# A change to a kernel

A Trainium2 kernel in Tile for eight cores. Each change is traced through the code before it is run; then its result is given, and at the end why.

## The inputs

From the reference program:

~~~python
D_MODEL = 2048
BATCH = 1
SEQ = 256
DEPTH = 1
D_MIX = D_MODEL
D_RG = D_MIX // 2
D_S5 = D_MIX - D_RG
RG_HEADS = 16
RG_HEAD_DIM = D_RG // RG_HEADS
RG_CONV_W = 4
RG_C = 8.0
S5_GROUP = 16
S5_GROUPS = D_S5 // S5_GROUP
S5_STATE = 64
DT_MIN = 1e-3
DT_MAX = 1e-1
D_FF = 3 * D_MODEL
FFN_CONV_W = 3
EPS = 1e-6
D_IN = 2 * D_RG + D_S5
kernel_name = "hymba_style_rglru_s5_convffn_block"
_first_inputs = setup_float32
_narrow_inputs = setup_float32
~~~

The reference program's inputs, by name, type and shape, before any split over the cores:

~~~text
x: bfloat16 [1, 256, 2048]
norm1_g: bfloat16 [1, 2048]
w_in: bfloat16 [1, 2048, 3072]
rg_conv_w: bfloat16 [1, 4, 1024]
rg_conv_b: bfloat16 [1, 1024]
rg_wa: bfloat16 [1, 16, 64, 64]
rg_ba: bfloat16 [1, 1024]
rg_wi: bfloat16 [1, 16, 64, 64]
rg_bi: bfloat16 [1, 1024]
rg_lambda: bfloat16 [1, 1024]
s5_log_dt: bfloat16 [1, 64]
s5_a_re: bfloat16 [1, 64, 64]
s5_a_im: bfloat16 [1, 64, 64]
s5_b_re: bfloat16 [1, 64, 64, 16]
s5_b_im: bfloat16 [1, 64, 64, 16]
s5_c_re: bfloat16 [1, 64, 16, 64]
s5_c_im: bfloat16 [1, 64, 16, 64]
s5_d: bfloat16 [1, 1024]
s5_w_glu: bfloat16 [1, 1024, 1024]
s5_b_glu: bfloat16 [1, 1024]
out_norm_rg_g: bfloat16 [1, 1024]
out_norm_s5_g: bfloat16 [1, 1024]
w_out: bfloat16 [1, 2048, 2048]
norm2_g: bfloat16 [1, 2048]
ffn_w_up: bfloat16 [1, 2048, 12288]
ffn_conv_w: bfloat16 [1, 3, 12288]
ffn_conv_b: bfloat16 [1, 12288]
ffn_w_down: bfloat16 [1, 6144, 2048]
final_norm_g: bfloat16 [2048]
~~~

## The kernel

This version passes the check below.

~~~python
import math
import concourse.bass as bass
import concourse.tile as tile
from concourse import mybir
ALL = ("core_a", "core_b", "hbm")
F32 = mybir.dt.float32
BF = mybir.dt.bfloat16
I32 = mybir.dt.int32
ACT = mybir.ActivationFunctionType
ALU = mybir.AluOpType
AX = mybir.AxisListType
L = 4
NC_ = 256 // L
T = 256
EPS = 1e-6
GROUPS = [list(range(8))]
def input_shard_spec():
    return {
        "rg_conv_w": (None, None, ALL),
        "rg_conv_b": (None, ALL),
        "rg_wa": (None, ALL, None, None),
        "rg_ba": (None, ALL),
        "rg_wi": (None, ALL, None, None),
        "rg_bi": (None, ALL),
        "rg_lambda": (None, ALL),
        "s5_log_dt": (None, ALL),
        "s5_a_re": (None, ALL, None),
        "s5_a_im": (None, ALL, None),
        "s5_b_re": (None, ALL, None, None),
        "s5_b_im": (None, ALL, None, None),
        "s5_c_re": (None, ALL, None, None),
        "s5_c_im": (None, ALL, None, None),
        "s5_d": (None, ALL),
        "s5_w_glu": (None, None, ALL),
        "s5_b_glu": (None, ALL),
        "w_out": (None, None, ALL),
        "norm2_g": (None, ALL),
        "ffn_w_down": (None, None, ALL),
        "final_norm_g": (ALL,),
    }
def kernel(tc: tile.TileContext, ins: dict, outs: list) -> None:
    nc = tc.nc
    out = outs[0]
    pid = nc.partition_id()
    V, S, G, PE, SP = nc.vector, nc.scalar, nc.gpsimd, nc.tensor, nc.sync
    def tt(eng, o, a, b, op):
        return eng.tensor_tensor(out=o, in0=a, in1=b, op=op)
    def ts(eng, o, a, s1, s2, op0, op1=None):
        if op1 is None:
            return eng.tensor_scalar(out=o, in0=a, scalar1=s1, scalar2=None, op0=op0)
        return eng.tensor_scalar(out=o, in0=a, scalar1=s1, scalar2=s2, op0=op0, op1=op1)
    def stt(o, a, s, b, op0, op1):
        return V.scalar_tensor_tensor(out=o, in0=a, scalar=s, in1=b, op0=op0, op1=op1)
    with (
        tc.sbuf_pool(name="sb", bufs=1) as sb,
        tc.sbuf_pool(name="wk", bufs=2) as wk,
        tc.sbuf_pool(name="tp2", bufs=6) as tp2,
        tc.sbuf_pool(name="tp1", bufs=7) as tp1,
        tc.psum_pool(name="pb", bufs=1) as pb,
        tc.psum_pool(name="ps", bufs=4) as ps,
    ):
        def st(shape, dt, name):
            return sb.tile(shape, dt, name=name)
        def tg_(shape, dt, tag, name):
            return sb.tile(shape, dt, tag=tag, name=name)
        def f2k(shape, name):
            return tp2.tile(shape, F32, tag="f2k", name=name)
        def f1k(name):
            return tp1.tile([128, 256], F32, tag="f1k", name=name)
        def bank():
            return ps.tile([128, 512], F32, tag="s", name="s")
        def big():
            return pb.tile([128, 4, 512], F32, tag="big", name="big")
        x_sb = tg_([128, 2, 2048], BF, "xf", "x_sb")
        x_src = ins["x"][0].rearrange("(h p) d -> p h d", p=128)
        for c in range(4):
            SP.dma_start(out=x_sb[:, :, c * 512:(c + 1) * 512], in_=x_src[:, :, c * 512:(c + 1) * 512])
        prow = st([128, 128], BF, "prow")
        G.memset(prow[:], 0.0)
        R = {}
        row = 0
        def prm(key, src, n):
            nonlocal row
            R[key] = row
            G.dma_start(out=prow[row:row + n, :], in_=src)
            row += n
        one = lambda k: ins[k][0].rearrange("(n c) -> n c", c=128)
        prm("g1", one("norm1_g"), 16)
        prm("are", ins["s5_a_re"][0].rearrange("(i g) p -> i (g p)", g=2), 4)
        prm("aim", ins["s5_a_im"][0].rearrange("(i g) p -> i (g p)", g=2), 4)
        prm("cw", ins["rg_conv_w"][0], 4)
        prm("cb", one("rg_conv_b"), 1)
        prm("ba", one("rg_ba"), 1)
        prm("bi", one("rg_bi"), 1)
        prm("lam", one("rg_lambda"), 1)
        prm("d", one("s5_d"), 1)
        prm("bg", one("s5_b_glu"), 1)
        prm("grg", one("out_norm_rg_g"), 8)
        prm("gs5", one("out_norm_s5_g"), 8)
        prm("g2", one("norm2_g"), 2)
        R["fw"] = row
        for half in range(2):
            for k in range(3):
                src = ins["ffn_conv_w"][0][k, bass.ds(pid * 768 + half * 6144, 768)]
                G.dma_start(out=prow[row:row + 6, :], in_=src.rearrange("(n c) -> n c", c=128))
                row += 6
        R["fb"] = row
        for half in range(2):
            src = ins["ffn_conv_b"][0][bass.ds(pid * 768 + half * 6144, 768)]
            G.dma_start(out=prow[row:row + 6, :], in_=src.rearrange("(n c) -> n c", c=128))
            row += 6
        ldt = st([4, 2], BF, "ldt")
        G.dma_start(out=ldt[:], in_=ins["s5_log_dt"][0].rearrange("(i g) -> i g", g=2))
        b_sb = st([128, 2, 4, 16], BF, "b_sb")
        c_sb = st([128, 2, 64], BF, "c_sb")
        for r, nm in enumerate(("re", "im")):
            G.dma_start(out=b_sb[:, r], in_=ins["s5_b_" + nm][0].rearrange("(i g) p h -> (g p) i h", g=2))
            G.dma_start(out=c_sb[:, r], in_=ins["s5_c_" + nm][0].rearrange("g h p -> (g h) p"))
        gw = st([128, 2, 128], BF, "gw")
        G.memset(gw[:], 0.0)
        for r, nm in enumerate(("rg_wa", "rg_wi")):
            for h in range(2):
                G.dma_start(out=gw[h * 64:(h + 1) * 64, r, h * 64:(h + 1) * 64], in_=ins[nm][0, h])
        fg = st([128, 256], BF, "fg")
        G.dma_start(out=fg[:], in_=ins["final_norm_g"][:].unsqueeze(0).to_broadcast([128, 256]))
        w_in = tg_([128, 16, 3, 128], BF, "wh", "w_in")
        wi_src = ins["w_in"][0].rearrange("(k p) (s c) -> p k s c", p=128, s=3)
        for c in range(4):
            for s_ in range(3):
                SP.dma_start(out=w_in[:, c * 4:(c + 1) * 4, s_, :],
                             in_=wi_src[:, c * 4:(c + 1) * 4, s_, bass.ds(pid * 128, 128)])
        w_glu = st([128, 8, 128], BF, "w_glu")
        SP.dma_start(out=w_glu[:], in_=ins["s5_w_glu"][0].rearrange("(k p) c -> p k c", p=128))
        w_out = st([128, 16, 256], BF, "w_out")
        SP.dma_start(out=w_out[:], in_=ins["w_out"][0].rearrange("(k p) c -> p k c", p=128))
        w_up = st([128, 16, 2, 768], BF, "w_up")
        wu_src = ins["ffn_w_up"][0].rearrange("(k p) (s c) -> p k s c", p=128, s=2)
        for c in range(4):
            for s_ in range(2):
                SP.dma_start(out=w_up[:, c * 4:(c + 1) * 4, s_, :],
                             in_=wu_src[:, c * 4:(c + 1) * 4, s_, bass.ds(pid * 768, 768)])
        w_dn = st([128, 8, 6, 256], BF, "w_dn")
        wd_src = ins["ffn_w_down"][0].rearrange("(r b p) c -> p r b c", p=128, b=6)
        for c in range(4):
            SP.dma_start(out=w_dn[:, 2 * c:2 * c + 2], in_=wd_src[:, 2 * c:2 * c + 2])
        idf = st([128, 128], F32, "idf")
        G.memset(idf[:], 0.0)
        G.affine_select(out=idf[:], in_=idf[:], compare_op=ALU.not_equal, fill=1.0, base=0,
                        pattern=[[-1, 128]], channel_multiplier=1)
        idb = st([128, 128], BF, "idb")
        V.tensor_copy(out=idb[:], in_=idf[:])
        onesf = st([128, 128], F32, "onesf")
        V.memset(onesf[:], 1.0)
        onesb = st([128, 1], BF, "onesb")
        V.memset(onesb[:], 1.0)
        mhalf = st([128, 2], F32, "mhalf")
        V.memset(mhalf[:], -0.5)
        xT = tg_([128, 16, 256], BF, "xo", "xT")
        ssq = st([128, 4], F32, "ssq")
        xt_ps = big()
        xtv = xt_ps[:].rearrange("p b f -> p (b f)").bitcast(BF).rearrange("p (k t) -> p k t", t=256)
        pT = bank()
        PE.transpose(out=pT[:, 0:64].bitcast(BF), in_=prow[:], identity=idb[:])
        P = st([128, 128], F32, "P")
        V.tensor_copy(out=P[:], in_=pT[:, 0:64].bitcast(BF))
        def pc(key, i=0, n=1):
            return P[:, R[key] + i:R[key] + i + n]
        junk = f2k([128, 512], "junk")[:].bitcast(BF)
        for c in range(4):
            for k in range(4 * c, 4 * c + 4):
                for h in range(2):
                    PE.transpose(out=xtv[:, k, h * 128:(h + 1) * 128], in_=x_sb[:, h, k * 128:(k + 1) * 128],
                                 identity=idb[:])
            tt(V, xT[:, 4 * c:4 * c + 4, :], xtv[:, 4 * c:4 * c + 4, :],
               pc("g1", 4 * c, 4).unsqueeze(2).to_broadcast([128, 4, 256]), ALU.mult)
        for h in range(2):
            for q in range(2):
                S.activation(out=junk, in_=x_sb[:, h, q * 1024:(q + 1) * 1024], func=ACT.Square,
                             accum_out=ssq[:, 2 * h + q:2 * h + q + 1])
        def rstd_bcast(sum2, n, name):
            ms = wk.tile([128, 2], F32, name="ms_" + name)
            ts(V, ms[:], sum2, 1.0 / n, EPS, ALU.mult, ALU.add)
            rs = wk.tile([128, 2], F32, name="rs_" + name)
            tt(G, rs[:], ms[:], mhalf[:], ALU.pow)
            dg = wk.tile([128, 2, 128], F32, tag="dg", name="dg_" + name)
            rb_ps = bank()
            for h in range(2):
                ts(V, dg[:, h], idf[:], rs[:, h:h + 1], None, ALU.mult)
                PE.matmul(out=rb_ps[:, h * 128:(h + 1) * 128], lhsT=onesf[:], rhs=dg[:, h], start=True, stop=True)
            rb = st([128, 256], F32, "rb_" + name)
            V.tensor_copy(out=rb[:], in_=rb_ps[:, 0:256])
            return rb, rs
        ss2 = st([128, 2], F32, "ss2")
        V.tensor_reduce(out=ss2[:], in_=ssq[:].rearrange("p (h q) -> p h q", q=2), axis=AX.X, op=ALU.add)
        rb1, _ = rstd_bcast(ss2[:], 2048, "n1")
        ldx = st([4, 2, 64], BF, "ldx")
        V.tensor_copy(out=ldx[:], in_=ldt[:].unsqueeze(2).to_broadcast([4, 2, 64]))
        ldp = bank()
        PE.transpose(out=ldp[:, 0:2].bitcast(BF), in_=ldx[:].rearrange("p a b -> p (a b)"), identity=idb[0:4, 0:4])
        dt = st([128, 4], F32, "dt")
        S.activation(out=dt[:], in_=ldp[:, 0:2].bitcast(BF), func=ACT.Exp)
        al = st([128, 4], F32, "al")
        S.activation(out=al[:, 0:1], in_=pc("lam"), func=ACT.Abs)
        S.activation(out=al[:, 1:2], in_=al[:, 0:1], func=ACT.Exp, scale=-1.0)
        S.activation(out=al[:, 2:3], in_=al[:, 1:2], func=ACT.Ln, bias=1.0)
        spm = st([128, 4], F32, "spm")
        ts(V, spm[:, 2:3], pc("lam"), -1.0, 0.0, ALU.mult, ALU.max)
        tt(V, spm[:, 3:4], spm[:, 2:3], al[:, 2:3], ALU.add)
        ts(V, spm[:, 0:1], spm[:, 3:4], 4.0, None, ALU.mult)
        ts(V, spm[:, 1:2], spm[:, 3:4], -4.0, None, ALU.mult)
        hb = st([128, 4], F32, "hb")
        for i, k in enumerate(("ba", "bi", "bg")):
            ts(V, hb[:, i:i + 1], pc(k), 0.5, None, ALU.mult)
        KN = NC_ + L + 1
        kv = st([128, KN], F32, "kv")
        G.iota(kv[:, 0:NC_], pattern=[[L, NC_]], base=0, channel_multiplier=0, allow_small_or_imprecise_dtypes=True)
        G.iota(kv[:, NC_:KN], pattern=[[1, L + 1]], base=0, channel_multiplier=0, allow_small_or_imprecise_dtypes=True)
        kx = kv[:, NC_:KN]
        ad = st([128, 2, 4], F32, "ad")
        tt(V, ad[:, 0], pc("are", 0, 4), dt[:], ALU.mult)
        tt(V, ad[:, 1], pc("aim", 0, 4), dt[:], ALU.mult)
        magt = st([128, 4, L + 1], F32, "magt")
        tt(V, magt[:], ad[:, 0].unsqueeze(2).to_broadcast([128, 4, L + 1]),
           kx.unsqueeze(1).to_broadcast([128, 4, L + 1]), ALU.mult)
        mag = st([128, 4, L + 1], F32, "mag")
        S.activation(out=mag[:], in_=magt[:], func=ACT.Exp)
        MAGIC = 12582912.0
        fr = st([128, 3, 4], F32, "fr")
        ts(V, fr[:, 0], ad[:, 1], 1.0 / (2 * math.pi), None, ALU.mult)
        ts(V, fr[:, 1], fr[:, 0], MAGIC, -MAGIC, ALU.add, ALU.add)
        tt(V, fr[:, 2], fr[:, 0], fr[:, 1], ALU.subtract)
        ts(V, fr[:, 2], fr[:, 2], -0.5, 0.5, ALU.max, ALU.min)
        ang = f2k([128, 2, 4, KN], "ang")
        rnd = f2k([128, 2, 4, KN], "rnd")
        tt(V, ang[:, 1], fr[:, 2].unsqueeze(2).to_broadcast([128, 4, KN]),
           kv[:].unsqueeze(1).to_broadcast([128, 4, KN]), ALU.mult)
        ts(V, ang[:, 0], ang[:, 1], 0.25, None, ALU.add)
        ts(V, rnd[:], ang[:], MAGIC, -MAGIC, ALU.add, ALU.add)
        tt(V, ang[:], ang[:], rnd[:], ALU.subtract)
        cs = st([128, 2, 4, KN], F32, "cs")
        S.activation(out=cs[:], in_=ang[:], func=ACT.Sin, scale=6.283185)
        cosc, sinc = cs[:, 0, :, 0:NC_], cs[:, 1, :, 0:NC_]
        Ak = st([128, 2, 4, L + 1], F32, "Ak")
        for r in range(2):
            tt(V, Ak[:, r], cs[:, r, :, NC_:KN], mag[:], ALU.mult)
        rho = st([128, 4, 2, NC_], F32, "rho")
        V.memset(rho[:], 0.0)
        for r in range(2):
            V.tensor_copy(out=rho[:, :, r, 1:NC_], in_=mag[:, :, L:L + 1].to_broadcast([128, 4, NC_ - 1]))
        sm = st([128, 8, 4], F32, "sm")
        are, aim = pc("are", 0, 4), pc("aim", 0, 4)
        tt(V, sm[:, 0], are, are, ALU.mult)
        tt(V, sm[:, 1], aim, aim, ALU.mult)
        tt(V, sm[:, 0], sm[:, 0], sm[:, 1], ALU.add)
        V.reciprocal(out=sm[:, 1], in_=sm[:, 0])
        ts(V, sm[:, 2], Ak[:, 0, :, 1], -1.0, None, ALU.add)
        ni = Ak[:, 1, :, 1]
        tt(V, sm[:, 3], sm[:, 2], are, ALU.mult)
        tt(V, sm[:, 4], ni, aim, ALU.mult)
        tt(V, sm[:, 3], sm[:, 3], sm[:, 4], ALU.add)
        tt(V, sm[:, 5], ni, are, ALU.mult)
        tt(V, sm[:, 6], sm[:, 2], aim, ALU.mult)
        tt(V, sm[:, 5], sm[:, 5], sm[:, 6], ALU.subtract)
        tt(V, sm[:, 3], sm[:, 3], sm[:, 1], ALU.mult)
        tt(V, sm[:, 5], sm[:, 5], sm[:, 1], ALU.mult)
        sre = sm[:, 3].unsqueeze(2).to_broadcast([128, 4, L])
        sim = sm[:, 5].unsqueeze(2).to_broadcast([128, 4, L])
        wt = st([128, 4, 4, L], F32, "wt")
        A0, A1 = Ak[:, 0, :, 0:L], Ak[:, 1, :, 0:L]
        wre, wim = st([128, 4, L], F32, "wre"), st([128, 4, L], F32, "wim")
        tt(V, wt[:, 0], A0, sre, ALU.mult)
        tt(V, wt[:, 1], A1, sim, ALU.mult)
        tt(V, wt[:, 2], A0, sim, ALU.mult)
        tt(V, wt[:, 3], A1, sre, ALU.mult)
        tt(V, wre[:], wt[:, 0], wt[:, 1], ALU.subtract)
        tt(V, wim[:], wt[:, 2], wt[:, 3], ALU.add)
        X = st([128, L, 2, 4, 2, 16], BF, "X")
        G.memset(X[:], 0.0)
        cbx = tg_([128, 3072], F32, "ch", "cbx")
        bx = cbx[:, 2048:3072].rearrange("p (a i j c) -> p a i j c", a=4, i=4, j=L)
        cx = cbx[:, 0:2048].rearrange("p (a i j c) -> p a i j c", a=4, i=4, j=L)
        def bc_b(r):
            return b_sb[:, r].unsqueeze(2).to_broadcast([128, 4, L, 16])
        def bc_w(w):
            return w[:].unsqueeze(3).to_broadcast([128, 4, L, 16])
        tt(V, bx[:, 0], bc_b(0), bc_w(wre), ALU.mult)
        tt(V, bx[:, 1], bc_b(1), bc_w(wim), ALU.mult)
        tt(G, bx[:, 2], bc_b(1), bc_w(wre), ALU.mult)
        tt(G, bx[:, 3], bc_b(0), bc_w(wim), ALU.mult)
        for h in range(2):
            pr = slice(64 * h, 64 * h + 64)
            for r, op in enumerate((ALU.subtract, ALU.add)):
                tt(V if r == 0 else G, X[pr, :, r, :, h, :].rearrange("p t i c -> p i t c"),
                   bx[pr, 2 * r], bx[pr, 2 * r + 1], op)
        wtp = bank()
        wtv = wtp[:].bitcast(BF).rearrange("p (n s) -> p n s", s=128)
        for t_ in range(L):
            for r in range(2):
                PE.transpose(out=wtv[:, 2 * t_ + r, :], in_=X[:, t_, r].rearrange("p i g c -> p (i g c)"),
                             identity=idb[:])
        WT = st([128, 2 * L, 128], BF, "WT")
        V.tensor_copy(out=WT[:], in_=wtv)
        pi = st([128, 1], I32, "pi")
        G.iota(pi[:], pattern=[[0, 1]], base=0, channel_multiplier=1)
        pj = st([128, 2], I32, "pj")
        ts(V, pj[:, 0:1], pi[:], 4, 1, ALU.arith_shift_right, ALU.bitwise_and)
        msk = st([128, 2], F32, "msk")
        V.tensor_copy(out=msk[:, 1:2], in_=pj[:, 0:1])
        ts(V, msk[:, 0:1], msk[:, 1:2], -1.0, 1.0, ALU.mult, ALU.add)
        xc = st([128, 2, 2, 64], BF, "xc")
        for h in range(2):
            ts(V, xc[:, :, h, :], c_sb[:], msk[:, h:h + 1], None, ALU.mult)
        ctp = bank()
        ctv = ctp[:, 0:128].bitcast(BF).rearrange("p (r c) -> p r c", r=2)
        for r in range(2):
            PE.transpose(out=ctv[:, r], in_=xc[:, r].rearrange("p h s -> p (h s)"), identity=idb[:])
        CT = st([128, 2, 4, 32], BF, "CT")
        CTn = st([128, 4, 32], BF, "CTn")
        V.tensor_copy(out=CT[:], in_=ctv.rearrange("p r (i c) -> p r i c", i=4))
        ts(V, CTn[:], CT[:, 1], -1.0, None, ALU.mult)
        CP = st([128, 2, 4, L, 32], BF, "CP")
        def bc_c(r):
            return CT[:, r].unsqueeze(2).to_broadcast([128, 4, L, 32])
        def bc_a(r):
            return Ak[:, r, :, 1:L + 1].unsqueeze(3).to_broadcast([128, 4, L, 32])
        tt(G, cx[:, 0], bc_c(0), bc_a(0), ALU.mult)
        tt(G, cx[:, 1], bc_c(1), bc_a(1), ALU.mult)
        tt(V, cx[:, 2], bc_c(0), bc_a(1), ALU.mult)
        tt(V, cx[:, 3], bc_c(1), bc_a(0), ALU.mult)
        tt(G, CP[:, 0], cx[:, 0], cx[:, 1], ALU.subtract)
        stt(CP[:, 1], cx[:, 2], -1.0, cx[:, 3], ALU.mult, ALU.subtract)
        kp = bank()
        kpv = kp[:, 0:L * 32].rearrange("p (t c) -> p t c", t=L)
        for i in range(4):
            for t_ in range(L):
                for r in range(2):
                    PE.matmul(out=kpv[32 * i:32 * i + 32, t_, :], lhsT=X[:, t_, r, i].rearrange("p g c -> p (g c)"),
                              rhs=CT[:, 0, i, :] if r == 0 else CTn[:, i, :], start=(r == 0), stop=(r == 1),
                              skip_group_check=True, tile_position=(0, 32 * i))
        KT = st([128, L, 128], BF, "KT")
        G.memset(KT[:], 0.0)
        for i in range(4):
            V.tensor_copy(out=KT[32 * i:32 * i + 32, :, 32 * i:32 * i + 32], in_=kpv[32 * i:32 * i + 32])
        dgd = st([128, 128], BF, "dgd")
        ts(V, dgd[:], idf[:], pc("d"), None, ALU.mult)
        dgc = st([128, 4, 128], BF, "dgc")
        for k in range(4):
            ts(V, dgc[:, k], idf[:], pc("cw", k), None, ALU.mult)
        for hf, key in enumerate(("grg", "gs5")):
            tt(G, w_out[:, 8 * hf:8 * hf + 8, :], w_out[:, 8 * hf:8 * hf + 8, :],
               pc(key, 0, 8).unsqueeze(2).to_broadcast([128, 8, 256]), ALU.mult)
        pj_ps = [bank() for _ in range(3)]
        for s_ in (2, 0, 1):
            for k in range(16):
                PE.matmul(out=pj_ps[s_][:, 0:256], lhsT=w_in[:, k, s_, :], rhs=xT[:, k, :],
                          start=(k == 0), stop=(k == 15))
        u_s5 = st([128, L, NC_], BF, "u_s5")
        tt(V, u_s5[:].rearrange("p j c -> p c j"), pj_ps[2][:, 0:256].rearrange("p (c j) -> p c j", j=L),
           rb1[:].rearrange("p (c j) -> p c j", j=L), ALU.mult)
        u_rg = st([128, 260], BF, "u_rg")
        V.memset(u_rg[:, 0:4], 0.0)
        tt(V, u_rg[:, 4:260], pj_ps[0][:, 0:256], rb1[:], ALU.mult)
        gate = st([128, 256], F32, "gate")
        tt(V, gate[:], pj_ps[1][:, 0:256], rb1[:], ALU.mult)
        vp = big()
        for i in range(4):
            for r in range(2):
                for j in range(L):
                    PE.matmul(out=vp[:, i, r * NC_:(r + 1) * NC_],
                              lhsT=WT[32 * i:32 * i + 32, 2 * (L - 1 - j) + r, :],
                              rhs=u_s5[32 * i:32 * i + 32, j, :], start=(j == 0), stop=(j == L - 1),
                              tile_position=(32 * i, 0))
        vv = vp[:, :, 0:2 * NC_].rearrange("p i (r c) -> p i r c", r=2)
        def rot(tab, r):
            return tab.unsqueeze(2).to_broadcast([128, 4, 2, NC_])
        pcos, psin = f2k([128, 4, 2, NC_], "pcos"), f2k([128, 4, 2, NC_], "psin")
        tcos = st([128, 4, 2, NC_], F32, "tcos")
        tsin = st([128, 4, 2, NC_], F32, "tsin")
        for r in range(2):
            G.tensor_copy(out=tcos[:, :, r, :], in_=cosc)
            G.tensor_copy(out=tsin[:, :, r, :], in_=sinc)
        tt(V, pcos[:], vv, tcos[:], ALU.mult)
        tt(V, psin[:], vv, tsin[:], ALU.mult)
        vr = f2k([128, 4, 2, NC_], "vr")
        tt(V, vr[:, :, 0], pcos[:, :, 0], psin[:, :, 1], ALU.add)
        tt(V, vr[:, :, 1], pcos[:, :, 1], psin[:, :, 0], ALU.subtract)
        gs = f2k([128, 4, 2, NC_], "gs")
        fl = lambda t_: t_[:].rearrange("p i r c -> p (i r c)")
        V.tensor_tensor_scan(out=fl(gs), data0=fl(rho), data1=fl(vr), initial=0.0, op0=ALU.mult, op1=ALU.add)
        hc, hs = st([128, 4, 2, NC_], BF, "hc"), st([128, 4, 2, NC_], BF, "hs")
        tt(V, hc[:], gs[:], tcos[:], ALU.mult)
        tt(V, hs[:], gs[:], tsin[:], ALU.mult)
        H = st([128, 4, 2, NC_ + 2], BF, "H")
        V.memset(H[:, :, :, 0:2], 0.0)
        tt(V, H[:, :, 0, 2:], hc[:, :, 0], hs[:, :, 1], ALU.subtract)
        tt(V, H[:, :, 1, 2:], hc[:, :, 1], hs[:, :, 0], ALU.add)
        yp = bank()
        yv = yp[:, 0:256].rearrange("p (j c) -> p j c", j=L)
        for t_ in range(L):
            PE.matmul(out=yv[:, t_:L, :], lhsT=KT[:, t_, :], rhs=u_s5[:, 0:L - t_, :],
                      start=(t_ == 0), stop=False, skip_group_check=True)
        PE.matmul(out=yv, lhsT=dgd[:], rhs=u_s5[:], start=False, stop=False, skip_group_check=True)
        for j in range(L):
            for i in range(4):
                for r in range(2):
                    PE.matmul(out=yv[32 * i:32 * i + 32, j, :], lhsT=CP[:, r, i, j, :],
                              rhs=H[:, i, r, 1:NC_ + 1], start=False, stop=(j == L - 1 and r == 1),
                              skip_group_check=True, tile_position=(0, 32 * i))
        z = st([128, 256], BF, "z")
        S.activation(out=z[:].rearrange("p (c j) -> p j c", j=L), in_=yv, func=ACT.Gelu_apprx_tanh)
        zh = st([128, 256], F32, "zh")
        ts(G, zh[:], z[:], 0.5, 0.0, ALU.mult, ALU.add)
        cp = bank()
        for k in range(4):
            PE.matmul(out=cp[:, 0:256], lhsT=dgc[:, k, :], rhs=u_rg[:, 1 + k:257 + k], start=(k == 0), stop=(k == 3))
        uc = st([128, 256], BF, "uc")
        S.activation(out=uc[:], in_=cp[:, 0:256], func=ACT.Identity, bias=pc("cb"))
        gp = bank()
        gp2 = bank()
        PE.matmul(out=gp[:, 0:256], lhsT=gw[:, 0, :], rhs=uc[:], start=True, stop=True)
        PE.matmul(out=gp2[:, 0:256], lhsT=gw[:, 1, :], rhs=uc[:], start=True, stop=True)
        tr, ti = f1k("tr"), f1k("ti")
        S.activation(out=tr[:], in_=gp[:, 0:256], func=ACT.Tanh, scale=0.5, bias=hb[:, 0:1])
        S.activation(out=ti[:], in_=gp2[:, 0:256], func=ACT.Tanh, scale=0.5, bias=hb[:, 1:2])
        a_ = f1k("a_")
        S.activation(out=a_[:], in_=tr[:], func=ACT.Exp, scale=spm[:, 1:2], bias=spm[:, 1:2])
        th = f1k("th")
        S.activation(out=th[:], in_=tr[:], func=ACT.Tanh, scale=spm[:, 0:1], bias=spm[:, 0:1])
        q = f1k("q")
        stt(q[:], a_[:], 0.25, a_[:], ALU.mult, ALU.mult)
        stt(q[:], q[:], 0.25, th[:], ALU.add, ALU.mult)
        halft = st([128, 256], F32, "halft")
        V.memset(halft[:], 0.5)
        mu = f1k("mu")
        tt(G, mu[:], q[:], halft[:], ALU.pow)
        gi = f1k("gi")
        stt(gi[:], ti[:], 1.0, uc[:], ALU.add, ALU.mult)
        bb = f1k("bb")
        tt(V, bb[:], mu[:], gi[:], ALU.mult)
        hh = f1k("hh")
        V.tensor_tensor_scan(out=hh[:], data0=a_[:], data1=bb[:], initial=0.0, op0=ALU.mult, op1=ALU.add)
        gg = f1k("gg")
        S.activation(out=gg[:], in_=gate[:], func=ACT.Gelu_apprx_tanh)
        yrg = st([128, 256], BF, "yrg")
        tt(V, yrg[:], gg[:], hh[:], ALU.mult)
        z_all = st([128, 8, 256], BF, "z_all")
        rg_all = st([128, 8, 256], BF, "rg_all")
        s5_all = st([128, 8, 256], BF, "s5_all")
        x1_all = st([128, 8, 2, 256], BF, "x1_all")
        sq_all = st([128, 8, 2], F32, "sq_all")
        h_lo = tg_([128, 3, 8, 256], BF, "wh", "h_lo")
        h_hi = tg_([128, 3, 8, 256], BF, "ch", "h_hi")
        h_all = [(h_lo if b < 3 else h_hi)[:, b % 3] for b in range(6)]
        o_all = tg_([128, 8, 2, 256], BF, "xo", "o_all")
        oq_all = st([128, 8, 2], F32, "oq_all")
        shared = [z_all, rg_all, s5_all, x1_all, sq_all, h_lo, h_hi, o_all, oq_all]
        with tc.collective(replica_groups=GROUPS, shared_outs=[t_[:] for t_ in shared], sems=13) as cc:
            sems = list(cc.sems)
            def gather(dst, src):
                sem = sems.pop(0)
                if len(src.shape) == 2:
                    pat = "R p f -> S p R f"
                else:
                    pat = "R p a f -> S p R a f"
                inc = cc.remote_dma_broadcast_einops(dst, src[:], remote_sem=sem, repeat=pat)
                cc.wait_inc(sem, inc, acquire=[dst])
            gather(z_all[:], z)
            gather(rg_all[:], yrg)
            gl = bank()
            for k in range(8):
                PE.matmul(out=gl[:, 0:256], lhsT=w_glu[:, k, :], rhs=z_all[:, k, :], start=(k == 0), stop=(k == 7))
            tg = f1k("tg")
            S.activation(out=tg[:], in_=gl[:, 0:256], func=ACT.Tanh, scale=0.5, bias=hb[:, 2:3])
            ys5 = st([128, 256], BF, "ys5")
            stt(ys5[:], tg[:], 1.0, zh[:], ALU.add, ALU.mult)
            gather(s5_all[:], ys5)
            op_ = big()
            rbs = []
            sqb = tg_([128, 2, 8, 256], BF, "xf", "sqb")
            for hf, src in enumerate((rg_all, s5_all)):
                for m in range(2):
                    for k in range(8):
                        PE.matmul(out=op_[:, 2 * hf + m, 0:256], lhsT=w_out[:, 8 * hf + k, m * 128:(m + 1) * 128],
                                  rhs=src[:, k, :], start=(k == 0), stop=(k == 7))
                sq = sqb[:, hf]
                S.activation(out=sq[:, 0:3], in_=src[:, 0:3], func=ACT.Square)
                tt(V, sq[:, 3:8], src[:, 3:8], src[:, 3:8], ALU.mult)
                sp_ = bank()
                for h in range(2):
                    for k in range(8):
                        PE.matmul(out=sp_[:, h:h + 1], lhsT=sq[:, k, h * 128:(h + 1) * 128], rhs=onesb[:],
                                  start=(k == 0), stop=(k == 7))
                rb, _ = rstd_bcast(sp_[:, 0:2], 1024, f"m{hf}")
                rbs.append(rb)
            xr = f2k([128, 2, 256], "xr")
            opv = lambda hf: op_[:, 2 * hf:2 * hf + 2, 0:256]
            rbb = lambda rb: rb[:].unsqueeze(1).to_broadcast([128, 2, 256])
            xrs = st([128, 2, 256], BF, "xrs")
            x_own = f1k("x_own")[:].bitcast(BF).rearrange("p (h c) -> p h c", h=2)
            SP.dma_start(out=x_own, in_=x_src[:, :, bass.ds(pid * 256, 256)])
            xop = bank()
            xov = xop[:, 0:256].bitcast(BF).rearrange("p (m t) -> p m t", m=2)
            for m in range(2):
                for h in range(2):
                    PE.transpose(out=xov[:, m, h * 128:(h + 1) * 128], in_=x_own[:, h, m * 128:(m + 1) * 128],
                                 identity=idb[:])
            V.tensor_copy(out=xrs[:], in_=xov)
            tt(V, xr[:], opv(0), rbb(rbs[0]), ALU.mult)
            tt(G, xr[:], xr[:], xrs[:], ALU.add)
            x1 = f2k([128, 2, 256], "x1")
            tt(V, x1[:], opv(1), rbb(rbs[1]), ALU.mult)
            tt(V, x1[:], x1[:], xr[:], ALU.add)
            x1g = st([128, 2, 256], BF, "x1g")
            for m in range(2):
                ts(V, x1g[:, m], x1[:, m], pc("g2", m), None, ALU.mult)
            gather(x1_all[:], x1g)
            x1b = st([128, 2, 256], BF, "x1b")
            x1q = st([128, 2, 256], BF, "x1q")
            S.activation(out=x1q[:], in_=x1[:], func=ACT.Square)
            V.tensor_copy(out=x1b[:], in_=x1[:])
            sp_ = bank()
            for h in range(2):
                for m in range(2):
                    PE.matmul(out=sp_[:, h:h + 1], lhsT=x1q[:, m, h * 128:(h + 1) * 128], rhs=onesb[:],
                              start=(m == 0), stop=(m == 1))
            sqo = st([128, 2], F32, "sqo")
            V.tensor_copy(out=sqo[:], in_=sp_[:, 0:2])
            gather(sq_all[:], sqo)
            s2 = st([128, 2], F32, "s2")
            V.tensor_reduce(out=s2[:], in_=sq_all[:].rearrange("p r h -> p h r"), axis=AX.X, op=ALU.add)
            rb2, _ = rstd_bcast(s2[:], 2048, "n2")
            for b in range(6):
                up = bank()
                upv = up[:].rearrange("p (s t) -> p s t", s=2)
                for s_ in range(2):
                    for k in range(16):
                        PE.matmul(out=upv[:, s_], lhsT=w_up[:, k, s_, b * 128:(b + 1) * 128],
                                  rhs=x1_all[:, k // 2, k % 2, :], start=(k == 0), stop=(k == 15))
                ub = f2k([128, 2, 258], "ub")
                V.memset(ub[:, :, 0:2], 0.0)
                tt(V, ub[:, :, 2:258], upv, rbb(rb2), ALU.mult)
                cg = f2k([128, 2, 256], "cg")
                for s_ in range(2):
                    wc = lambda k: pc("fw", (s_ * 3 + k) * 6 + b)
                    S.activation(out=cg[:, s_], in_=ub[:, s_, 2:258], func=ACT.Identity, scale=wc(2),
                                 bias=pc("fb", s_ * 6 + b))
                    stt(cg[:, s_], ub[:, s_, 1:257], wc(1), cg[:, s_], ALU.mult, ALU.add)
                    stt(cg[:, s_], ub[:, s_, 0:256], wc(0), cg[:, s_], ALU.mult, ALU.add)
                ge = f1k("ge")
                S.activation(out=ge[:], in_=cg[:, 0], func=ACT.Gelu_apprx_tanh)
                hb_ = wk.tile([128, 256], BF, tag="hb_", name="hb_")
                tt(V, hb_[:], ge[:], cg[:, 1], ALU.mult)
                gather(h_all[b], hb_)
            dn = big()
            for h in range(2):
                for m in range(2):
                    PE.matmul(out=dn[:, h, m * 128:(m + 1) * 128], lhsT=x1b[:, m, h * 128:(h + 1) * 128], rhs=idb[:],
                              start=(m == 0), stop=False, skip_group_check=True)
            for b in range(6):
                for r in range(8):
                    for h in range(2):
                        PE.matmul(out=dn[:, h, 0:256], lhsT=h_all[b][:, r, h * 128:(h + 1) * 128], rhs=w_dn[:, r, b, :],
                                  start=False, stop=(b == 5 and r == 7), skip_group_check=True)
            og = st([128, 2, 256], BF, "og")
            oq = st([128, 2], F32, "oq")
            for h in range(2):
                S.activation(out=f1k("ju")[:], in_=dn[:, h, 0:256], func=ACT.Square, accum_out=oq[:, h:h + 1])
            tt(V, og[:], dn[:, 0:2, 0:256], fg[:].unsqueeze(1).to_broadcast([128, 2, 256]), ALU.mult)
            gather(o_all[:], og)
            gather(oq_all[:], oq)
        o2 = st([128, 2], F32, "o2")
        V.tensor_reduce(out=o2[:], in_=oq_all[:].rearrange("p r h -> p h r"), axis=AX.X, op=ALU.add)
        ms = st([128, 2], F32, "ms")
        ts(V, ms[:], o2[:], 1.0 / 2048, EPS, ALU.mult, ALU.add)
        rs = st([128, 2], F32, "rs")
        tt(G, rs[:], ms[:], mhalf[:], ALU.pow)
        fin = tg_([128, 2, 8, 256], BF, "xf", "fin")
        for h in range(2):
            ts(V, fin[:, h], o_all[:, :, h, :], rs[:, h:h + 1], None, ALU.mult)
            SP.dma_start(out=out[0, h * 128:(h + 1) * 128, :], in_=fin[:, h].rearrange("p r c -> p (r c)"))
~~~

## The check

Each version is built for the chip and then run in the instruction-level simulator with its race detector on. The run must end, and the outputs must be finite and agree with the reference within bounds. A version can fail by a data race, a semaphore race, a deadlock, NaN or inf, wrong values, a read of memory that it has not written, or a refusal by the build. The simulator fills memory that was never written with NaN and refuses most reads of bytes that still belong to an earlier tile. Tile gives a tile its slot at its first write; tiles of one tag take their slots in the order in which the code first writes them, while other ready work may be reordered; a deadlock over slots is found when the kernel is built. The race detector takes semaphore waits and drains, with what follows from them, as order. Queue order serves between TensorE's matmuls and transposes, except in the row-tile case below; on another engine it does not order a compute instruction's write after an earlier compute instruction's read, whatever the distance. It also counts as data races, when nothing orders them, two engines on one PSUM bank and 32-partition quadrant, reads included; two matmuls from different row tiles of one tiling mode into one bank and quadrant; and two Pool instructions in which different Q7 cores both read or both write the same 16 partitions, the cores being counted from each operand's start partition. A wait on an engine's compute instruction covers its earlier compute instructions. Most reads of SBUF or PSUM bytes last written under another tensor's name are refused, padding included.

## Change 1, to the kernel above

~~~diff
--- before.py
+++ after.py
@@ -71,78 +71,6 @@
             return ps.tile([128, 512], F32, tag="s", name="s")
         def big():
             return pb.tile([128, 4, 512], F32, tag="big", name="big")
-        x_sb = tg_([128, 2, 2048], BF, "xf", "x_sb")
-        x_src = ins["x"][0].rearrange("(h p) d -> p h d", p=128)
-        for c in range(4):
-            SP.dma_start(out=x_sb[:, :, c * 512:(c + 1) * 512], in_=x_src[:, :, c * 512:(c + 1) * 512])
-        prow = st([128, 128], BF, "prow")
-        G.memset(prow[:], 0.0)
-        R = {}
-        row = 0
-        def prm(key, src, n):
-            nonlocal row
-            R[key] = row
-            G.dma_start(out=prow[row:row + n, :], in_=src)
-            row += n
-        one = lambda k: ins[k][0].rearrange("(n c) -> n c", c=128)
-        prm("g1", one("norm1_g"), 16)
-        prm("are", ins["s5_a_re"][0].rearrange("(i g) p -> i (g p)", g=2), 4)
-        prm("aim", ins["s5_a_im"][0].rearrange("(i g) p -> i (g p)", g=2), 4)
-        prm("cw", ins["rg_conv_w"][0], 4)
-        prm("cb", one("rg_conv_b"), 1)
-        prm("ba", one("rg_ba"), 1)
-        prm("bi", one("rg_bi"), 1)
-        prm("lam", one("rg_lambda"), 1)
-        prm("d", one("s5_d"), 1)
-        prm("bg", one("s5_b_glu"), 1)
-        prm("grg", one("out_norm_rg_g"), 8)
-        prm("gs5", one("out_norm_s5_g"), 8)
-        prm("g2", one("norm2_g"), 2)
-        R["fw"] = row
-        for half in range(2):
-            for k in range(3):
-                src = ins["ffn_conv_w"][0][k, bass.ds(pid * 768 + half * 6144, 768)]
-                G.dma_start(out=prow[row:row + 6, :], in_=src.rearrange("(n c) -> n c", c=128))
-                row += 6
-        R["fb"] = row
-        for half in range(2):
-            src = ins["ffn_conv_b"][0][bass.ds(pid * 768 + half * 6144, 768)]
-            G.dma_start(out=prow[row:row + 6, :], in_=src.rearrange("(n c) -> n c", c=128))
-            row += 6
-        ldt = st([4, 2], BF, "ldt")
-        G.dma_start(out=ldt[:], in_=ins["s5_log_dt"][0].rearrange("(i g) -> i g", g=2))
-        b_sb = st([128, 2, 4, 16], BF, "b_sb")
-        c_sb = st([128, 2, 64], BF, "c_sb")
-        for r, nm in enumerate(("re", "im")):
-            G.dma_start(out=b_sb[:, r], in_=ins["s5_b_" + nm][0].rearrange("(i g) p h -> (g p) i h", g=2))
-            G.dma_start(out=c_sb[:, r], in_=ins["s5_c_" + nm][0].rearrange("g h p -> (g h) p"))
-        gw = st([128, 2, 128], BF, "gw")
-        G.memset(gw[:], 0.0)
-        for r, nm in enumerate(("rg_wa", "rg_wi")):
-            for h in range(2):
-                G.dma_start(out=gw[h * 64:(h + 1) * 64, r, h * 64:(h + 1) * 64], in_=ins[nm][0, h])
-        fg = st([128, 256], BF, "fg")
-        G.dma_start(out=fg[:], in_=ins["final_norm_g"][:].unsqueeze(0).to_broadcast([128, 256]))
-        w_in = tg_([128, 16, 3, 128], BF, "wh", "w_in")
-        wi_src = ins["w_in"][0].rearrange("(k p) (s c) -> p k s c", p=128, s=3)
-        for c in range(4):
-            for s_ in range(3):
-                SP.dma_start(out=w_in[:, c * 4:(c + 1) * 4, s_, :],
-                             in_=wi_src[:, c * 4:(c + 1) * 4, s_, bass.ds(pid * 128, 128)])
-        w_glu = st([128, 8, 128], BF, "w_glu")
-        SP.dma_start(out=w_glu[:], in_=ins["s5_w_glu"][0].rearrange("(k p) c -> p k c", p=128))
-        w_out = st([128, 16, 256], BF, "w_out")
-        SP.dma_start(out=w_out[:], in_=ins["w_out"][0].rearrange("(k p) c -> p k c", p=128))
-        w_up = st([128, 16, 2, 768], BF, "w_up")
-        wu_src = ins["ffn_w_up"][0].rearrange("(k p) (s c) -> p k s c", p=128, s=2)
-        for c in range(4):
-            for s_ in range(2):
-                SP.dma_start(out=w_up[:, c * 4:(c + 1) * 4, s_, :],
-                             in_=wu_src[:, c * 4:(c + 1) * 4, s_, bass.ds(pid * 768, 768)])
-        w_dn = st([128, 8, 6, 256], BF, "w_dn")
-        wd_src = ins["ffn_w_down"][0].rearrange("(r b p) c -> p r b c", p=128, b=6)
-        for c in range(4):
-            SP.dma_start(out=w_dn[:, 2 * c:2 * c + 2], in_=wd_src[:, 2 * c:2 * c + 2])
         idf = st([128, 128], F32, "idf")
         G.memset(idf[:], 0.0)
         G.affine_select(out=idf[:], in_=idf[:], compare_op=ALU.not_equal, fill=1.0, base=0,
@@ -155,16 +83,90 @@
         V.memset(onesb[:], 1.0)
         mhalf = st([128, 2], F32, "mhalf")
         V.memset(mhalf[:], -0.5)
+        x_sb = tg_([128, 2, 2048], BF, "xf", "x_sb")
+        x_src = ins["x"][0].rearrange("(h p) d -> p h d", p=128)
+        for c in range(4):
+            SP.dma_start(out=x_sb[:, :, c * 512:(c + 1) * 512], in_=x_src[:, :, c * 512:(c + 1) * 512])
+        R = {}
+        prows, pcols, ncols = [], [], []
+        def group(eng, entries):
+            t_ = st([128, 128], BF, f"prow{len(prows)}")
+            row = 0
+            for key, src, n in entries:
+                R[key] = (len(prows), row)
+                dst = t_[row:row + n, :]
+                if len(src.shape) == 3:
+                    dst = dst.rearrange("(a n) c -> a n c", a=src.shape[0])
+                eng.dma_start(out=dst, in_=src)
+                row += n
+            prows.append(t_)
+            ncols.append(row)
+        def spread(g):
+            n = ncols[g]
+            pT = bank()
+            v = pT[:, 0:n // 2 + n % 2].bitcast(BF)[:, 0:n]
+            PE.transpose(out=v, in_=prows[g][0:n, :], identity=idb[0:n, 0:n])
+            t_ = st([128, n], F32, f"P{g}")
+            V.tensor_copy(out=t_[:], in_=v)
+            pcols.append(t_)
+        def pc(key, i=0, n=1):
+            g, row = R[key]
+            return pcols[g][:, row + i:row + i + n]
+        one = lambda k: ins[k][0].rearrange("(n c) -> n c", c=128)
+        ldt = st([4, 2], BF, "ldt")
+        S.dma_start(out=ldt[:], in_=ins["s5_log_dt"][0].rearrange("(i g) -> i g", g=2))
+        group(S, [
+            ("are", ins["s5_a_re"][0].rearrange("(i g) p -> i (g p)", g=2), 4),
+            ("aim", ins["s5_a_im"][0].rearrange("(i g) p -> i (g p)", g=2), 4),
+            ("g1", one("norm1_g"), 16),
+        ])
+        b_sb = st([128, 2, 4, 16], BF, "b_sb")
+        c_sb = st([128, 2, 64], BF, "c_sb")
+        for r, nm in enumerate(("re", "im")):
+            G.dma_start(out=b_sb[:, r], in_=ins["s5_b_" + nm][0].rearrange("(i g) p h -> (g p) i h", g=2))
+            G.dma_start(out=c_sb[:, r], in_=ins["s5_c_" + nm][0].rearrange("g h p -> (g h) p"))
+        group(G, [
+            ("cw", ins["rg_conv_w"][0], 4),
+            ("cb", one("rg_conv_b"), 1),
+            ("ba", one("rg_ba"), 1),
+            ("bi", one("rg_bi"), 1),
+            ("lam", one("rg_lambda"), 1),
+            ("d", one("s5_d"), 1),
+            ("bg", one("s5_b_glu"), 1),
+        ])
+        gw = st([128, 2, 128], BF, "gw")
+        V.memset(gw[:], 0.0)
+        for r, nm in enumerate(("rg_wa", "rg_wi")):
+            for h in range(2):
+                G.dma_start(out=gw[h * 64:(h + 1) * 64, r, h * 64:(h + 1) * 64], in_=ins[nm][0, h])
+        w_in = tg_([128, 16, 3, 128], BF, "wh", "w_in")
+        wi_src = ins["w_in"][0].rearrange("(k p) (s c) -> p k s c", p=128, s=3)
+        for s_ in (2, 0, 1):
+            for c in range(2):
+                SP.dma_start(out=w_in[:, c * 8:(c + 1) * 8, s_, :],
+                             in_=wi_src[:, c * 8:(c + 1) * 8, s_, bass.ds(pid * 128, 128)])
+        w_glu = st([128, 8, 128], BF, "w_glu")
+        SP.dma_start(out=w_glu[:], in_=ins["s5_w_glu"][0].rearrange("(k p) c -> p k c", p=128))
+        w_out = st([128, 16, 256], BF, "w_out")
+        wo_src = ins["w_out"][0].rearrange("(k p) c -> p k c", p=128)
+        for c in range(2):
+            SP.dma_start(out=w_out[:, 8 * c:8 * c + 8], in_=wo_src[:, 8 * c:8 * c + 8])
+        w_up = st([128, 16, 2, 768], BF, "w_up")
+        wu_src = ins["ffn_w_up"][0].rearrange("(k p) (s c) -> p k s c", p=128, s=2)
+        for hf in range(2):
+            for c in range(4):
+                for s_ in range(2):
+                    SP.dma_start(out=w_up[:, c * 4:(c + 1) * 4, s_, hf * 384:hf * 384 + 384],
+                                 in_=wu_src[:, c * 4:(c + 1) * 4, s_, bass.ds(pid * 768 + hf * 384, 384)])
+        w_dn = st([128, 8, 6, 256], BF, "w_dn")
+        wd_src = ins["ffn_w_down"][0].rearrange("(r b p) c -> p r b c", p=128, b=6)
+        for c in range(8):
+            SP.dma_start(out=w_dn[:, c], in_=wd_src[:, c])
         xT = tg_([128, 16, 256], BF, "xo", "xT")
         ssq = st([128, 4], F32, "ssq")
         xt_ps = big()
         xtv = xt_ps[:].rearrange("p b f -> p (b f)").bitcast(BF).rearrange("p (k t) -> p k t", t=256)
-        pT = bank()
-        PE.transpose(out=pT[:, 0:64].bitcast(BF), in_=prow[:], identity=idb[:])
-        P = st([128, 128], F32, "P")
-        V.tensor_copy(out=P[:], in_=pT[:, 0:64].bitcast(BF))
-        def pc(key, i=0, n=1):
-            return P[:, R[key] + i:R[key] + i + n]
+        spread(0)
         junk = f2k([128, 512], "junk")[:].bitcast(BF)
         for c in range(4):
             for k in range(4 * c, 4 * c + 4):
@@ -199,13 +201,9 @@
         PE.transpose(out=ldp[:, 0:2].bitcast(BF), in_=ldx[:].rearrange("p a b -> p (a b)"), identity=idb[0:4, 0:4])
         dt = st([128, 4], F32, "dt")
         S.activation(out=dt[:], in_=ldp[:, 0:2].bitcast(BF), func=ACT.Exp)
-        al = st([128, 4], F32, "al")
-        S.activation(out=al[:, 0:1], in_=pc("lam"), func=ACT.Abs)
-        S.activation(out=al[:, 1:2], in_=al[:, 0:1], func=ACT.Exp, scale=-1.0)
-        S.activation(out=al[:, 2:3], in_=al[:, 1:2], func=ACT.Ln, bias=1.0)
+        spread(1)
         spm = st([128, 4], F32, "spm")
-        ts(V, spm[:, 2:3], pc("lam"), -1.0, 0.0, ALU.mult, ALU.max)
-        tt(V, spm[:, 3:4], spm[:, 2:3], al[:, 2:3], ALU.add)
+        S.activation(out=spm[:, 3:4], in_=pc("lam"), func=ACT.Softplus, scale=-1.0)
         ts(V, spm[:, 0:1], spm[:, 3:4], 4.0, None, ALU.mult)
         ts(V, spm[:, 1:2], spm[:, 3:4], -4.0, None, ALU.mult)
         hb = st([128, 4], F32, "hb")
@@ -346,6 +344,18 @@
         dgc = st([128, 4, 128], BF, "dgc")
         for k in range(4):
             ts(V, dgc[:, k], idf[:], pc("cw", k), None, ALU.mult)
+        group(G, [
+            ("grg", one("out_norm_rg_g"), 8),
+            ("gs5", one("out_norm_s5_g"), 8),
+            ("g2", one("norm2_g"), 2),
+            ("fw0", ins["ffn_conv_w"][0][:, bass.ds(pid * 768, 768)].rearrange("k (n c) -> k n c", c=128), 18),
+            ("fw1", ins["ffn_conv_w"][0][:, bass.ds(pid * 768 + 6144, 768)].rearrange("k (n c) -> k n c", c=128), 18),
+            ("fb0", ins["ffn_conv_b"][0][bass.ds(pid * 768, 768)].rearrange("(n c) -> n c", c=128), 6),
+            ("fb1", ins["ffn_conv_b"][0][bass.ds(pid * 768 + 6144, 768)].rearrange("(n c) -> n c", c=128), 6),
+        ])
+        fg = st([128, 256], BF, "fg")
+        G.dma_start(out=fg[:], in_=ins["final_norm_g"][:].unsqueeze(0).to_broadcast([128, 256]))
+        spread(2)
         for hf, key in enumerate(("grg", "gs5")):
             tt(G, w_out[:, 8 * hf:8 * hf + 8, :], w_out[:, 8 * hf:8 * hf + 8, :],
                pc(key, 0, 8).unsqueeze(2).to_broadcast([128, 8, 256]), ALU.mult)
@@ -429,10 +439,8 @@
         q = f1k("q")
         stt(q[:], a_[:], 0.25, a_[:], ALU.mult, ALU.mult)
         stt(q[:], q[:], 0.25, th[:], ALU.add, ALU.mult)
-        halft = st([128, 256], F32, "halft")
-        V.memset(halft[:], 0.5)
         mu = f1k("mu")
-        tt(G, mu[:], q[:], halft[:], ALU.pow)
+        S.activation(out=mu[:], in_=q[:], func=ACT.Sqrt)
         gi = f1k("gi")
         stt(gi[:], ti[:], 1.0, uc[:], ALU.add, ALU.mult)
         bb = f1k("bb")
@@ -451,10 +459,10 @@
         h_lo = tg_([128, 3, 8, 256], BF, "wh", "h_lo")
         h_hi = tg_([128, 3, 8, 256], BF, "ch", "h_hi")
         h_all = [(h_lo if b < 3 else h_hi)[:, b % 3] for b in range(6)]
-        o_all = tg_([128, 8, 2, 256], BF, "xo", "o_all")
-        oq_all = st([128, 8, 2], F32, "oq_all")
+        o_all = tg_([128, 2, 8, 256], BF, "xo", "o_all")
+        oq_all = st([128, 2, 8, 1], F32, "oq_all")
         shared = [z_all, rg_all, s5_all, x1_all, sq_all, h_lo, h_hi, o_all, oq_all]
-        with tc.collective(replica_groups=GROUPS, shared_outs=[t_[:] for t_ in shared], sems=13) as cc:
+        with tc.collective(replica_groups=GROUPS, shared_outs=[t_[:] for t_ in shared], sems=15) as cc:
             sems = list(cc.sems)
             def gather(dst, src):
                 sem = sems.pop(0)
@@ -541,9 +549,9 @@
                 tt(V, ub[:, :, 2:258], upv, rbb(rb2), ALU.mult)
                 cg = f2k([128, 2, 256], "cg")
                 for s_ in range(2):
-                    wc = lambda k: pc("fw", (s_ * 3 + k) * 6 + b)
+                    wc = lambda k: pc(f"fw{s_}", k * 6 + b)
                     S.activation(out=cg[:, s_], in_=ub[:, s_, 2:258], func=ACT.Identity, scale=wc(2),
-                                 bias=pc("fb", s_ * 6 + b))
+                                 bias=pc(f"fb{s_}", b))
                     stt(cg[:, s_], ub[:, s_, 1:257], wc(1), cg[:, s_], ALU.mult, ALU.add)
                     stt(cg[:, s_], ub[:, s_, 0:256], wc(0), cg[:, s_], ALU.mult, ALU.add)
                 ge = f1k("ge")
@@ -556,25 +564,26 @@
                 for m in range(2):
                     PE.matmul(out=dn[:, h, m * 128:(m + 1) * 128], lhsT=x1b[:, m, h * 128:(h + 1) * 128], rhs=idb[:],
                               start=(m == 0), stop=False, skip_group_check=True)
-            for b in range(6):
-                for r in range(8):
-                    for h in range(2):
+            for h in range(2):
+                for b in range(6):
+                    for r in range(8):
                         PE.matmul(out=dn[:, h, 0:256], lhsT=h_all[b][:, r, h * 128:(h + 1) * 128], rhs=w_dn[:, r, b, :],
                                   start=False, stop=(b == 5 and r == 7), skip_group_check=True)
-            og = st([128, 2, 256], BF, "og")
-            oq = st([128, 2], F32, "oq")
+            oqs = []
             for h in range(2):
-                S.activation(out=f1k("ju")[:], in_=dn[:, h, 0:256], func=ACT.Square, accum_out=oq[:, h:h + 1])
-            tt(V, og[:], dn[:, 0:2, 0:256], fg[:].unsqueeze(1).to_broadcast([128, 2, 256]), ALU.mult)
-            gather(o_all[:], og)
-            gather(oq_all[:], oq)
-        o2 = st([128, 2], F32, "o2")
-        V.tensor_reduce(out=o2[:], in_=oq_all[:].rearrange("p r h -> p h r"), axis=AX.X, op=ALU.add)
-        ms = st([128, 2], F32, "ms")
-        ts(V, ms[:], o2[:], 1.0 / 2048, EPS, ALU.mult, ALU.add)
-        rs = st([128, 2], F32, "rs")
-        tt(G, rs[:], ms[:], mhalf[:], ALU.pow)
-        fin = tg_([128, 2, 8, 256], BF, "xf", "fin")
+                oq = st([128, 1], F32, f"oq{h}")
+                og = st([128, 256], BF, f"og{h}")
+                S.activation(out=f1k("ju")[:], in_=dn[:, h, 0:256], func=ACT.Square, accum_out=oq[:])
+                tt(V, og[:], dn[:, h, 0:256], fg[:], ALU.mult)
+                gather(o_all[:, h], og)
+                gather(oq_all[:, h], oq)
         for h in range(2):
-            ts(V, fin[:, h], o_all[:, :, h, :], rs[:, h:h + 1], None, ALU.mult)
-            SP.dma_start(out=out[0, h * 128:(h + 1) * 128, :], in_=fin[:, h].rearrange("p r c -> p (r c)"))
+            o2 = st([128, 1], F32, f"o2{h}")
+            V.tensor_reduce(out=o2[:], in_=oq_all[:, h].rearrange("p r o -> p (r o)"), axis=AX.X, op=ALU.add)
+            ms = st([128, 1], F32, f"ms{h}")
+            ts(V, ms[:], o2[:], 1.0 / 2048, EPS, ALU.mult, ALU.add)
+            rs = st([128, 1], F32, f"rs{h}")
+            tt(G, rs[:], ms[:], mhalf[:, 0:1], ALU.pow)
+            fin = (z_all if h == 0 else rg_all)
+            ts(V, fin[:], o_all[:, h], rs[:], None, ALU.mult)
+            SP.dma_start(out=out[0, h * 128:(h + 1) * 128, :], in_=fin[:].rearrange("p r c -> p (r c)"))
~~~

### Trace

1. The hunks, in order.
 - The load block moves below `idf`, `idb`, `mhalf`. `prow`/`P` become three tiles, `prow0..2` and `P0..2`, through `group` and `spread`.
 - Loads of `ldt` and group 0 go to the ACT queue. The memset of `gw` moves to V. `w_in`, `w_out`, `w_up` and `w_dn` are cut into other pieces.
 - `al` goes; `spm[:, 3:4]` comes from `ACT.Softplus`.
 - Group 2, `fg` and `spread(2)` land before the `w_out` scaling.
 - `halft` goes; `mu` comes from `ACT.Sqrt`.
 - `o_all` is [128,2,8,256], `oq_all` [128,2,8,1], `sems=15`.
 - The `fw`/`fb` keys split by half.
 - The down projection runs h outermost, with `og{h}`, `oq{h}` and four gathers.
 - The tail runs per h, and `fin` is `z_all` or `rg_all`.

2. Without the memset of `prow`, are unwritten rows read? Group 0 has 4+4+16 = 24 rows, group 1 has 4+6·1 = 10, group 2 has 8+8+2+18+18+6+6 = 66. `in_=prows[g][0:n, :]` reads exactly those rows, with `identity=idb[0:n, 0:n]` as a matching square. No padding row is read, provided each DMA fills its rows; step 4 returns to the three-dimensional ones.

3. The transpose output is `pT[:, 0:n // 2 + n % 2].bitcast(BF)[:, 0:n]`: 12, 5 and 33 fp32 words for 24, 10 and 66 bf16 elements. The Trainium skill's PSUM page says a 2-byte transpose writes two slots as a word, and an odd count spills zero. All three counts are even, unit step, starting on a word, so each element lands properly. V then copies [128,n] into `P{g}`, whose readers stay within n columns.

4. The dims of `fw0`: the source `[:, ds(...768)]` becomes [3,6,128]. `dst = t_[18:36, :]` becomes `(a n) c -> a n c`, that is steps of 6 rows × 3, 1 row × 6, 1 element × 128. Does the second dim step partitions? Yes as written. The Trainium skill's page "DMA: Bandwidth & Descriptors" warns that an SBUF-side pattern whose non-leading dim steps whole partitions builds, runs and mis-addresses on the chip, inside the row of dim 0's partition. If carried out so, rows such as 19 of `prow2` would stay unwritten and the transpose would read NaN. The pair (6 rows × 3, 1 row × 6) is however one uniform run of 18 rows, rows 18..35 in ascending order, so it collapses to a legal single partition dim if the DMA lowering merges or cuts it. The printed lines do not show that lowering. It is a real exposure, without a certain failure; in flat indexing element (k,n,c) goes to row 18+6k+n.

5. Indices under that flat reading: `pc(f"fw{s_}", k * 6 + b)` reads column 18+6k+b for half 0, 36+6k+b for half 1. At s_=1, k=2, b=5 this is 36+17 = 53, the last of `fw1`. `fb0` starts at 54 and `fb1` at 60; b=5 gives 65, the last of 66. The old layout held the same values.

6. Is any `pc` called before its group exists? `g1`, `are` and `aim` follow `spread(0)`. `lam`, `ba`, `bi`, `bg`, `d`, `cw` and `cb` follow `spread(1)`. `grg`, `gs5`, `g2`, `fw*` and `fb*` follow `spread(2)`. `idb` is now built before all of them. Every name is in place.

7. Weight pieces: `w_in` for each s_ covers k 0..7 and 8..15. `w_up` covers columns 0..383 and 384..767 at source `pid * 768 + hf * 384`. `w_out` covers 8 k twice. `w_dn` covers r 0..7 singly. No gap, no overlap.

8. Softplus: the old value was max(-lam,0)+ln(1+exp(-|lam|)), which equals softplus(-lam); `scale=-1.0` gives that. `spm[:, 2:3]` is now unwritten; are there readers? Only columns 0, 1 and 3 are used. The skill does not list Softplus among its examples, whose list is open, so availability is a small residual risk.

9. Sqrt: `th` is tanh(4·sp·(tr+1)), with sp positive and tr at least -1, so `q` is not negative. The page "ScalarE: Activation LUTs" measures a 58 ULP error over [1,2), far below the bf16 rounding of `yrg`. The operands are SBUF fp32, legal on ACT.

10. Bank slots: tag `s` has 4 buffers. `spread(2)` takes one, freed after its V copy, before three live `pj_ps` banks. Could the transpose wait on something behind it? Its inputs are Pool-queue DMAs into fresh tiles, needing nothing from `pj_ps`. No cycle forms. Tag `xf` loses `fin` and still goes `x_sb` then `sqb`; `xo` still goes `xT` then `o_all`.

11. Semaphores: z, rg, s5, x1 and sq are 5; six blocks make 11; two halves with two gathers each make 15. `sems.pop(0)` empties 15 exactly. Shapes: `o_all[:, h]` is [128,8,256] with `og` [128,256]; `oq_all[:, h]` is [128,8,1] with `oq` [128,1]. Both take the two-dimensional pattern "R p f -> S p R f".

12. Accumulation in `dn`: each h owns one 512-fp32 bank. At m=0 `start=True` clears the bank's bits and fills columns 0:128; m=1 overwrites 128:256 because its bits are clear. Then 48 matmuls per h add. With h outermost, ACT and V read bank 0 while PE works in bank 1: are they in one bank? They are not. ACT and V both read bank h, which Tile orders under its same-bank tracking.

13. Tail: `fin` writes `z_all` and `rg_all`. Could a late remote write or a reader collide? Each was acquired through its own `wait_inc` before any read; the readers (PE for `gl`, PE/ACT/V for `rg_all`) are local and tracked by name. The store reads bytes V just wrote under the same name. The output column order is r·256+c, as before. `mhalf[:, 0:1]` matches `ms` [128,1], and the reduction flattens [128,8,1] to 8.

14. Weighing: no certain fault found. The riskiest new access is the `dst.rearrange("(a n) c -> a n c", ...)` store, closed only so far as its 18 rows form one uniform run; failing that, the first symptom would be unwritten rows of `prow2`. Softplus support comes second. The forecast leans to a pass.

Verdict before the run: it passes the check (chance of passing: 64 in 100).

### Result

The version read memory that it had not written, or went out of bounds.

~~~text
concourse.bass_interp.WorkerFailure: Worker process crashed during simulation: 1 (exit code 1), 2 (exit code 1), 3 (exit code 1), 4 (exit code 1), 5 (exit code 1), 6 (exit code 1), 7 (exit code 1), 8 (exit code 1)
Worker 1 raised ValueError: prow2_426: access pattern [[768, 3], [1, 768]] at element offset 2304, with 2-byte elements, spans bytes [0, 1536) of each partition, counted from the tensor's first byte there, but the tensor's bytes there are [0, 256). On trn2 a run past the end does not wrap into the next partition: it lands on whatever is allocated after the tensor in the same one. Keep the access inside the tensor, or allocate one tensor that covers the whole range
(The other workers' errors are in this exception's `raised`, and on stderr.)
~~~

## Why change 1 failed

Another version passed the same check. Against the failing version:

~~~diff
--- before.py
+++ after.py
@@ -94,10 +94,7 @@
             row = 0
             for key, src, n in entries:
                 R[key] = (len(prows), row)
-                dst = t_[row:row + n, :]
-                if len(src.shape) == 3:
-                    dst = dst.rearrange("(a n) c -> a n c", a=src.shape[0])
-                eng.dma_start(out=dst, in_=src)
+                eng.dma_start(out=t_[row:row + n, :], in_=src)
                 row += n
             prows.append(t_)
             ncols.append(row)
@@ -348,8 +345,12 @@
             ("grg", one("out_norm_rg_g"), 8),
             ("gs5", one("out_norm_s5_g"), 8),
             ("g2", one("norm2_g"), 2),
-            ("fw0", ins["ffn_conv_w"][0][:, bass.ds(pid * 768, 768)].rearrange("k (n c) -> k n c", c=128), 18),
-            ("fw1", ins["ffn_conv_w"][0][:, bass.ds(pid * 768 + 6144, 768)].rearrange("k (n c) -> k n c", c=128), 18),
+            ("fw00", ins["ffn_conv_w"][0][0, bass.ds(pid * 768, 768)].rearrange("(n c) -> n c", c=128), 6),
+            ("fw01", ins["ffn_conv_w"][0][1, bass.ds(pid * 768, 768)].rearrange("(n c) -> n c", c=128), 6),
+            ("fw02", ins["ffn_conv_w"][0][2, bass.ds(pid * 768, 768)].rearrange("(n c) -> n c", c=128), 6),
+            ("fw10", ins["ffn_conv_w"][0][0, bass.ds(pid * 768 + 6144, 768)].rearrange("(n c) -> n c", c=128), 6),
+            ("fw11", ins["ffn_conv_w"][0][1, bass.ds(pid * 768 + 6144, 768)].rearrange("(n c) -> n c", c=128), 6),
+            ("fw12", ins["ffn_conv_w"][0][2, bass.ds(pid * 768 + 6144, 768)].rearrange("(n c) -> n c", c=128), 6),
             ("fb0", ins["ffn_conv_b"][0][bass.ds(pid * 768, 768)].rearrange("(n c) -> n c", c=128), 6),
             ("fb1", ins["ffn_conv_b"][0][bass.ds(pid * 768 + 6144, 768)].rearrange("(n c) -> n c", c=128), 6),
         ])
@@ -549,7 +550,7 @@
                 tt(V, ub[:, :, 2:258], upv, rbb(rb2), ALU.mult)
                 cg = f2k([128, 2, 256], "cg")
                 for s_ in range(2):
-                    wc = lambda k: pc(f"fw{s_}", k * 6 + b)
+                    wc = lambda k: pc(f"fw{s_}{k}", b)
                     S.activation(out=cg[:, s_], in_=ub[:, s_, 2:258], func=ACT.Identity, scale=wc(2),
                                  bias=pc(f"fb{s_}", b))
                     stt(cg[:, s_], ub[:, s_, 1:257], wc(1), cg[:, s_], ALU.mult, ALU.add)
~~~

The fault is in `group`. For the entries `fw0` and `fw1` the source has shape [3, 6, 128], so `dst = dst.rearrange("(a n) c -> a n c", a=src.shape[0])` turns 18 partition rows of `prow2` into a pattern whose second dim steps one partition.

The message shows the arithmetic. `fw0` starts at row 8+8+2 = 18, and 18·128 is the element offset 2304. The first dim steps 6 rows, 6·128 = 768, three times. The dims 6 and 128 became one run of 768 elements, `[1, 768]`, which is 1536 bytes in one partition. The tensor has 128·2 = 256 bytes there, so the access is refused.

The deciding rule is in the message and on the Trainium skill's page "DMA: Bandwidth & Descriptors": the partition comes from dim 0 only, and a run past the row's end does not wrap.

The repair drops the `rearrange` and writes `t_[row:row + n, :]` for six two-dimensional entries `fw00` to `fw12`, with `wc` reading `pc(f"fw{s_}{k}", b)`. That cures it: each DMA steps partitions in dim 0 alone.

The chip's data would be harmed (not run): 1280 bytes would land past the row in each of partitions 18, 24 and 30, and the other rows of `fw0` would stay unwritten; `fw1` likewise.

The trace in hindsight. Step 4 went wrong. It found the place and the rule, then let it go: "collapses to a legal single partition dim if the DMA lowering merges or cuts it". That merge of 6 rows × 3 with 1 row × 6 was assumed. The merge that took place joined the inner dims, 1 row × 6 with 1 × 128, because 6·128 = 768 elements are contiguous in flat indexing; that is visible from `st([128, 128], BF, ...)`. The page cited gives no exemption for a uniform run, and its next entry says a run past the tensor's end does not wrap. The only exemption named is a DGE shape register, and no line here sets one up.

Step 2's "provided each DMA fills its rows" hung on that step, and step 5 recounted columns under the flat reading, which does not hold. Step 14 closed on the same assumption and put the first symptom at unwritten rows of `prow2`, which step 4 had the transpose read as NaN; the refusal came at the DMA's own access pattern.

The second risk named, Softplus, is not touched by the repair printed, and that version passed.

To carry over. When a DMA's SBUF side is rearranged to match a three-dimensional source, check that only dim 0 steps partitions, and multiply out the contiguous run of the later dims against the tensor's bytes per partition.
